# Grouping of the feature-tile pairs in the feed-forward down projection

A Trainium2 kernel in Tile, reviewed for correctness before it was run.

## The reference

~~~python
import math
import jax
import jax.numpy as jnp
from jax import lax
import numpy as np
D_MODEL = 1024
BATCH = 1
SEQ = 1024
DEPTH = 1
MEM_LEN = 256
MIX_W = 512
N_BRANCH = 3
CONV_K = 3
SB_HEADS = 8
SB_HEAD_DIM = MIX_W // SB_HEADS
SB_BLOCK = 128
RWKV_HEADS = 8
RWKV_HEAD = MIX_W // RWKV_HEADS
DECAY_LORA = 64
ICLR_LORA = 64
GATE_LORA = 128
VRES_LORA = 32
DECAY_SCALE = math.exp(-0.5)
CA_HEADS = 4
CA_HEAD_DIM = D_MODEL // CA_HEADS
FFN_DIM = 2816
FFN_CONV_K = 3
RMS_EPS = 1e-6
GN_EPS = 64e-5
CONV_COLS = 3 * MIX_W
SB_COLS = 3 * MIX_W
GATE_COLS = N_BRANCH * D_MODEL
RWKV_COLS = 3 * MIX_W + DECAY_LORA + ICLR_LORA + GATE_LORA
COMB_COLS = CONV_COLS + SB_COLS + GATE_COLS + RWKV_COLS
OFF_SB = CONV_COLS
OFF_GATE = OFF_SB + SB_COLS
OFF_RWKV = OFF_GATE + GATE_COLS
kernel_name = "hybrid_gated_conv_stickbreak_rwkv7_block"
def rms_norm(x, g):
    xf = x.astype(jnp.float32)
    y = xf * lax.rsqrt(jnp.mean(xf * xf, axis=-1, keepdims=True) + RMS_EPS)
    return (y * g.astype(jnp.float32)).astype(x.dtype)
def causal_dwconv(x, w):
    c = x.shape[-1]
    return lax.conv_general_dilated(
        x, w[:, None, :].astype(x.dtype), window_strides=(1,),
        padding=[(w.shape[0] - 1, 0)], dimension_numbers=("NWC", "WIO", "NWC"),
        feature_group_count=c)
def stick_breaking_attention(q, k, v):
    s_len, dh = q.shape[2], q.shape[3]
    scale = dh ** -0.5
    outs = []
    for i in range(s_len // SB_BLOCK):
        start, end = i * SB_BLOCK, (i + 1) * SB_BLOCK
        q_blk = q[:, :, start:end]
        k_blk, v_blk = k[:, :, :end], v[:, :, :end]
        z = jnp.einsum("bhqd,bhkd->bhqk", q_blk, k_blk).astype(jnp.float32) * scale
        q_pos = start + jnp.arange(SB_BLOCK)
        k_pos = jnp.arange(end)
        mask = k_pos[None, :] < q_pos[:, None]
        log_not = jnp.where(mask, jax.nn.log_sigmoid(-z), 0.0)
        suffix = lax.cumsum(log_not, axis=3, reverse=True) - log_not
        log_w = jax.nn.log_sigmoid(z) + suffix
        att = jnp.where(mask, jnp.exp(log_w), 0.0)
        outs.append(jnp.einsum("bhqk,bhkd->bhqd", att.astype(v.dtype), v_blk))
    return jnp.concatenate(outs, axis=2)
def rwkv7_time_mix(p, mu, w0, w_lora, a0, a_lora, g_lora, k_k, k_a, r_k, lnx_w, lnx_b,
                   v_first, v0, v_lora):
    b, s, _ = p.shape
    f32 = jnp.float32
    p = p.astype(f32)
    prev = jnp.pad(p, ((0, 0), (1, 0), (0, 0)))[:, :-1]
    p = p + mu.astype(f32) * (prev - p)
    w_ = MIX_W
    r, k, v = p[..., :w_], p[..., w_:2 * w_], p[..., 2 * w_:3 * w_]
    o = 3 * w_
    xw = p[..., o:o + DECAY_LORA]; o += DECAY_LORA
    xa = p[..., o:o + ICLR_LORA]; o += ICLR_LORA
    xg = p[..., o:o + GATE_LORA]; o += GATE_LORA
    log_decay = -DECAY_SCALE * jax.nn.sigmoid(w0 + jnp.tanh(xw) @ w_lora)
    a = jax.nn.sigmoid(a0 + xa @ a_lora)
    if v0 is None:
        v_first = v
    else:
        xv = p[..., o:o + VRES_LORA]
        v = v + (v_first - v) * jax.nn.sigmoid(v0 + xv @ v_lora)
    g = jax.nn.sigmoid(xg) @ g_lora
    def heads(t):
        return t.reshape(b, s, RWKV_HEADS, RWKV_HEAD)
    kk = heads(k * k_k)
    kk = kk / jnp.maximum(jnp.linalg.norm(kk, axis=-1, keepdims=True), 1e-12)
    k = k * (1.0 + (a - 1.0) * k_a)
    rh, kh, vh, ah, wh = heads(r), heads(k), heads(v), heads(a), heads(jnp.exp(log_decay))
    def step(state, inp):
        r_t, w_t, k_t, v_t, kk_t, a_t = inp
        sa = jnp.einsum("bhvk,bhk->bhv", state, kk_t)
        state = (state * w_t[:, :, None, :]
                 - sa[..., None] * (kk_t * a_t)[:, :, None, :]
                 + v_t[..., None] * k_t[:, :, None, :])
        return state, jnp.einsum("bhvk,bhk->bhv", state, r_t)
    xs = tuple(jnp.moveaxis(t, 1, 0) for t in (rh, wh, kh, vh, kk, ah))
    state0 = jnp.zeros((b, RWKV_HEADS, RWKV_HEAD, RWKV_HEAD), f32)
    _, out = lax.scan(step, state0, xs)
    out = jnp.moveaxis(out, 0, 1)
    mean = jnp.mean(out, axis=-1, keepdims=True)
    var = jnp.mean(jnp.square(out - mean), axis=-1, keepdims=True)
    out = ((out - mean) * lax.rsqrt(var + GN_EPS)).reshape(b, s, w_) * lnx_w + lnx_b
    bonus = (jnp.sum(rh * kh * r_k, axis=-1, keepdims=True) * vh).reshape(b, s, w_)
    return (out + bonus) * g, v_first
def hybrid_token_mixer(xn, w_comb, conv_w, mu_rwkv, w0, w_lora, a0, a_lora, g_lora, k_k, k_a,
                       r_k, lnx_w, lnx_b, branch_proj, gate_b, w_mix_out, v_first, vres):
    b, s, _ = xn.shape
    mu = mu_rwkv
    v0 = v_lora = None
    if vres is not None:
        w_vres, mu_vres, v0, v_lora = vres
        w_comb = jnp.concatenate([w_comb, w_vres], axis=1)
        mu = jnp.concatenate([mu_rwkv, mu_vres], axis=0)
    proj = xn @ w_comb
    c_b, c_c, c_x = jnp.split(proj[..., :OFF_SB], 3, axis=-1)
    y_conv = c_b * causal_dwconv(c_c * c_x, conv_w)
    q, k, v = jnp.split(proj[..., OFF_SB:OFF_GATE], 3, axis=-1)
    def to_heads(t):
        return t.reshape(b, s, SB_HEADS, SB_HEAD_DIM).transpose(0, 2, 1, 3)
    y_sb = stick_breaking_attention(to_heads(q), to_heads(k), to_heads(v))
    y_sb = y_sb.transpose(0, 2, 1, 3).reshape(b, s, MIX_W)
    y_rwkv, v_first = rwkv7_time_mix(proj[..., OFF_RWKV:], mu, w0, w_lora, a0, a_lora, g_lora,
                                     k_k, k_a, r_k, lnx_w, lnx_b, v_first, v0, v_lora)
    gates = jax.nn.sigmoid(
        proj[..., OFF_GATE:OFF_RWKV].reshape(b, s, N_BRANCH, D_MODEL).astype(jnp.float32)
        + gate_b).astype(xn.dtype)
    ys = jnp.stack([y_conv.astype(xn.dtype), y_sb.astype(xn.dtype), y_rwkv.astype(xn.dtype)],
                   axis=2)
    branches = jnp.einsum("bsnc,ncd->bsnd", ys, branch_proj)
    merged = jnp.einsum("bsnd,bsnd->bsd", gates, branches)
    return merged @ w_mix_out, v_first
def memory_cross_attention(hn, mem_n, wq, wkv, wo):
    b, s, _ = hn.shape
    m = mem_n.shape[1]
    q = (hn @ wq).reshape(b, s, CA_HEADS, CA_HEAD_DIM)
    k, v = jnp.split(mem_n @ wkv, 2, axis=-1)
    k = k.reshape(b, m, CA_HEADS, CA_HEAD_DIM)
    v = v.reshape(b, m, CA_HEADS, CA_HEAD_DIM)
    scores = jnp.einsum("bshd,bmhd->bhsm", q, k).astype(jnp.float32) * (CA_HEAD_DIM ** -0.5)
    probs = jax.nn.softmax(scores, axis=-1).astype(v.dtype)
    out = jnp.einsum("bhsm,bmhd->bshd", probs, v).reshape(b, s, D_MODEL)
    return out @ wo
def conv_ffn(hn, w_up, conv_w, conv_b, w_down):
    u = causal_dwconv(hn @ w_up, conv_w) + conv_b
    gate, val = jnp.split(u, 2, axis=-1)
    return (jax.nn.silu(gate) * val) @ w_down
def setup_inputs(seed: int = 0) -> dict:
    key = jax.random.key(seed)
    ks = iter(jax.random.split(key, 48))
    def nrm(shape, scale):
        return jax.random.normal(next(ks), shape, jnp.float32) * scale
    def gain(shape):
        return 1.0 + nrm(shape, 0.02)
    L, Lv, D, W, F = DEPTH, DEPTH - 1, D_MODEL, MIX_W, FFN_DIM
    return {
        "x": nrm((BATCH, SEQ, D), 1.0),
        "mem": nrm((BATCH, MEM_LEN, D), 1.0),
        "norm_mix": gain((L, D)),
        "w_comb": nrm((L, D, COMB_COLS), D ** -0.5),
        "conv_w": nrm((L, CONV_K, W), 0.5),
        "mu_rwkv": jax.random.uniform(next(ks), (L, RWKV_COLS), jnp.float32),
        "w0": 0.5 + nrm((L, W), 0.5),
        "w_lora": nrm((L, DECAY_LORA, W), 0.1),
        "a0": nrm((L, W), 0.3),
        "a_lora": nrm((L, ICLR_LORA, W), 0.1),
        "g_lora": nrm((L, GATE_LORA, W), GATE_LORA ** -0.5),
        "k_k": 1.0 + nrm((L, W), 0.1),
        "k_a": 1.0 + nrm((L, W), 0.1),
        "r_k": nrm((L, RWKV_HEADS, RWKV_HEAD), 0.1),
        "lnx_w": gain((L, W)),
        "lnx_b": nrm((L, W), 0.02),
        "w_vres": nrm((Lv, D, VRES_LORA), D ** -0.5),
        "mu_vres": jax.random.uniform(next(ks), (Lv, VRES_LORA), jnp.float32),
        "v0": nrm((Lv, W), 0.3),
        "v_lora": nrm((Lv, VRES_LORA, W), 0.1),
        "branch_proj": nrm((L, N_BRANCH, W, D), W ** -0.5),
        "gate_b": nrm((L, N_BRANCH, D), 0.01),
        "w_mix_out": nrm((L, D, D), D ** -0.5),
        "norm_ca": gain((L, D)),
        "norm_mem": gain((L, D)),
        "ca_wq": nrm((L, D, D), D ** -0.5),
        "ca_wkv": nrm((L, D, 2 * D), D ** -0.5),
        "ca_wo": nrm((L, D, D), D ** -0.5),
        "norm_ffn": gain((L, D)),
        "ffn_up": nrm((L, D, 2 * F), D ** -0.5),
        "ffn_conv_w": nrm((L, FFN_CONV_K, 2 * F), 0.5),
        "ffn_conv_b": nrm((L, 2 * F), 0.02),
        "ffn_down": nrm((L, F, D), F ** -0.5),
        "norm_final": gain((D,)),
    }
def reference(x, mem, norm_mix, w_comb, conv_w, mu_rwkv, w0, w_lora, a0, a_lora, g_lora, k_k,
              k_a, r_k, lnx_w, lnx_b, w_vres, mu_vres, v0, v_lora, branch_proj, gate_b,
              w_mix_out, norm_ca, norm_mem, ca_wq, ca_wkv, ca_wo, norm_ffn, ffn_up, ffn_conv_w,
              ffn_conv_b, ffn_down, norm_final):
    h = x
    v_first = None
    for l in range(DEPTH):
        vres = None if l == 0 else (w_vres[l - 1], mu_vres[l - 1], v0[l - 1], v_lora[l - 1])
        mix, v_first = hybrid_token_mixer(
            rms_norm(h, norm_mix[l]), w_comb[l], conv_w[l], mu_rwkv[l], w0[l], w_lora[l], a0[l],
            a_lora[l], g_lora[l], k_k[l], k_a[l], r_k[l], lnx_w[l], lnx_b[l], branch_proj[l],
            gate_b[l], w_mix_out[l], v_first, vres)
        h = h + mix
        h = h + memory_cross_attention(rms_norm(h, norm_ca[l]), rms_norm(mem, norm_mem[l]),
                                       ca_wq[l], ca_wkv[l], ca_wo[l])
        h = h + conv_ffn(rms_norm(h, norm_ffn[l]), ffn_up[l], ffn_conv_w[l], ffn_conv_b[l],
                         ffn_down[l])
    return rms_norm(h, norm_final)
_drawn_inputs = setup_inputs
def setup_inputs(seed=0):
    import zlib
    import numpy as np
    out = dict(_drawn_inputs(seed))
    spreads = {}
    factors = {'norm_mix': 2.794,
     'k_k': 8.0,
     'lnx_w': 8.0,
     'lnx_b': 8.0,
     'gate_b': 8.0,
     'norm_ca': 8.0,
     'norm_mem': 8.0,
     'norm_ffn': 5.396,
     'ffn_conv_b': 5.024,
     'norm_final': 2.842}
    for name, (base, spread) in spreads.items():
        noise = np.random.default_rng([zlib.crc32(name.encode()), seed]).standard_normal(out[name].shape)
        drawn = base * np.exp(spread * noise) if base else spread * noise
        out[name] = jnp.asarray(drawn.astype(out[name].dtype))
    for name, factor in factors.items():
        out[name] = (out[name] * factor).astype(out[name].dtype)
    return out
~~~

## The kernel before

This version deadlocked:

~~~text
DeadlockException: Deadlock detected!
Tile r_17913 (needed by I-18025, InstTensorTensor from kernel.py::1121) is waiting for a slot of tag 'r' (without tag= or offset=, a tile's tag is its name) of pool 'rawd' (bufs=18); all of that tag's slots are held by r_17887, r_17889, r_17891, r_17893, r_17895, r_17896, r_17898, r_17900, r_17902, r_17904, r_17905, r_17907, r_17909, r_17911, r_17914, r_17916, r_17918, r_17920.
If the tiles on a line above must be live at the same time, raise bufs= for their tag or give some of them another tag.
  line 1195, in kernel: with _tile.TileContext(nc) as tc:
~~~

Parts that the change does not touch are left out, as marked.

~~~python
import math
from contextlib import ExitStack
import concourse.bass as bass
import concourse.tile as tile
from concourse import mybir
from concourse.masks import make_identity
F32 = mybir.dt.float32
F32R = mybir.dt.float32r
AF = mybir.ActivationFunctionType
ALU = mybir.AluOpType
PSUM = bass.MemoryType.PSUM
DRAM = bass.MemoryType.DRAM
P = 128
D = 1024
T = 1024
KD = D // P
W = 512
MEM = 256
FF = 2816
NF = FF // P
NT = T // P
DS = math.exp(-0.5)
RMS_EPS = 1e-6
GN_EPS = 64e-5
OFF_SB = 3 * W
OFF_GATE = 6 * W
OFF_RWKV = OFF_GATE + 3 * D
SEG = 256
NSEG = T // SEG
CH = 64
CPS = SEG // CH
RIGHT = "right"
AX = mybir.AxisListType.X
FILL = "ggm" * 12 + "cccc"
FILL_R = 37
FILL_S = 2
MERGE = (0, 2, 1)
POOL_X = (4, 5, 6, 7)
POOL_T = ("t1", "t3", "t4")
AHEAD_TILES = 2
SGROUPS = (2, 3, 4)
RAWD = 18
OPD = 7
def hybrid_block(tc, A, out):
    nc = tc.nc
    v_, s_, g_, pe = nc.vector, nc.scalar, nc.gpsimd, nc.tensor
    dma = nc.sync.dma_start
    root = ExitStack()
    def pool(stack, name, bufs=1, space=None, side=None):
        kw = dict(name=name, bufs=bufs)
        if side is not None:
            kw["side"] = side
        if space is not None:
            kw["space"] = space
        if space is not DRAM:
            kw["reuse_waits"] = "tile"
        return stack.enter_context(tc.tile_pool(**kw))
    def f32(ap):
        return ap.bitcast(F32)
    with root:
        const = pool(root, "const")
        pd = pool(root, "pd", 2, PSUM)
        pq = pool(root, "pq", 4, PSUM)
        dram = pool(root, "dram", 1, DRAM)
        def PD():
            return pd.tile([P, 1024], F32, name="pd")
        def PQ():
            return pq.tile([P, 512], F32, name="pq")
        gate_d = dram.tile([3, KD, P, T], F32, name="gate_d")
        y_d = dram.tile([3, P, 4, T], F32, name="y_d")
        AR_d = dram.tile([NSEG, P, 4, CPS, 2, CH], F32, name="AR_d")
        BK_d = dram.tile([NSEG, P, 4, CPS, 2, CH], F32, name="BK_d")
        v_d = dram.tile([P, 4, T], F32, name="v_d")
        bon_d = dram.tile([P, 4, T], F32, name="bon_d")
        g_d = dram.tile([P, 4, T], F32, name="g_d")
        mk_d = dram.tile([P, 8, MEM], F32, name="mk_d")
        h_d = dram.tile([NT, P, D], F32, name="h_d")
        hid_d = dram.tile([NF, P, T], F32, name="hid_d")
        mv_d = dram.tile([P, 2, D], F32, name="mv_d")
        ident = const.tile([P, P], F32, name="ident")
        make_identity(nc, ident)
        mix = ExitStack()
        mcon = pool(mix, "mconst")
        bm = mcon.tile([P, P], F32, name="bm")
        v_.memset(bm, 0.0)
        v_.memset(bm[0:64, 0:64], 1.0)
        v_.memset(bm[64:128, 64:128], 1.0)
        gm = mcon.tile([P, P], F32, name="gm")
        g_.memset(gm, 1.0)
        for r0 in (0, 64):
            g_.affine_select(out=gm[r0:r0 + 64, 0:64], in_=gm[r0:r0 + 64, 0:64],
                             compare_op=ALU.is_gt, fill=0.0, base=0,
                             pattern=[[1, 64]], channel_multiplier=-1)
            g_.affine_select(out=gm[r0:r0 + 64, 64:128], in_=gm[r0:r0 + 64, 64:128],
                             compare_op=ALU.is_ge, fill=0.0, base=0,
                             pattern=[[1, 64]], channel_multiplier=-1)
        PC = mcon.tile([P, 4, 16], F32, name="PC")
        prm = mcon.tile([P, 78], F32, name="prm")
        prf = const.tile([P, 176], F32, name="prf")
        omm = mcon.tile([P, 14], F32, name="omm")
        prm_src = [("mu_rwkv", 0, 14), ("w0", 14, 4), ("a0", 18, 4), ("k_k", 22, 4),
                   ("k_a", 26, 4), ("r_k", 30, 4), ("lnx_w", 34, 4), ("lnx_b", 38, 4),
                   ("conv_w", 42, 12), ("gate_b", 54, 24)]
        OF = {n: o for n, o, _ in prm_src}
        def flat(ap):
            n = len(ap.shape)
            names = " ".join("abcd"[:n])
            return ap.rearrange(f"{names} -> ({names})") if n > 1 else ap
        def params():
            with tc.tile_pool(name="prow", bufs=1, reuse_waits="tile") as pr:
                rows = pr.tile([78, P], F32, name="rows")
                for n, o, r in prm_src:
                    dma(rows[o:o + r, :], flat(A[n]).rearrange("(r p) -> r p", p=P))
                ps = PQ()
                pe.transpose(out=ps[:, 0:78], in_=rows, identity=ident[0:78, 0:78])
                s_.copy(prm, ps[:, 0:78])
                v_.tensor_scalar(omm, prm[:, 0:14], -1.0, 1.0, ALU.mult, ALU.add)
                cw = A["ffn_conv_w"][0]
                for half in range(2):
                    rf = pr.tile([88, P], F32, name=f"rf{half}")
                    if half == 0:
                        dma(rf, cw[0:2].rearrange("k (r p) -> (k r) p", p=P))
                    else:
                        dma(rf[0:44, :], cw[2].rearrange("(r p) -> r p", p=P))
                        dma(rf[44:88, :], A["ffn_conv_b"][0].rearrange("(r p) -> r p", p=P))
                    ps = PQ()
                    pe.transpose(out=ps[:, 0:88], in_=rf, identity=ident[0:88, 0:88])
                    s_.copy(prf[:, half * 88:half * 88 + 88], ps[:, 0:88])
        def col(name, j):
            return prm[:, OF[name] + j:OF[name] + j + 1]
        def bcast_row(pl, ap, name):
            t = pl.tile([P, D], F32, name=name)
            dma(t, ap.to_broadcast([P, D]))
            return t
        def rsqrt(pl, v, n):
            r = pl.tile([P, n], F32, name="rs", bufs=4)
            t = pl.tile([P, n], F32, name="rt", bufs=4)
            s_.activation(t, v, AF.Sqrt)
            v_.reciprocal(r, t)
            v_.tensor_tensor(t, r, r, ALU.mult)
            v_.tensor_tensor(t, t, v, ALU.mult)
            v_.tensor_scalar(t, t, -0.5, 1.5, ALU.mult, ALU.add)
            v_.tensor_tensor(r, r, t, ALU.mult)
            return r
        def rms(pl, xt, junk=None):
            if junk is None:
                junk = pl.tile([P, D], F32, name="junk")
            ss = pl.tile([P, 1], F32, name="ss", bufs=4)
            s_.activation(junk, xt, AF.Square, accum_out=ss)
            v_.tensor_scalar(ss, ss, 1.0 / D, RMS_EPS, ALU.mult, ALU.add)
            return rsqrt(pl, ss, 1)
        def norm_T(pl, xts, gb, hi, lo, ahead=1, on_pool=()):
            ready = []
            for i in range(len(xts) + ahead):
                if i < len(xts):
                    if i in on_pool:
                        xg = pl.tile([P, D], F32, name="xg", bufs=2)
                        g_.tensor_tensor(xg, xts[i], gb, ALU.mult)
                    else:
                        xg = None
                    ready.append((xg, rms(pl, xts[i])))
                if i < ahead:
                    continue
                t = i - ahead
                xg, rs = ready.pop(0)
                xs = pl.tile([P, D], F32, name="xs", bufs=2)
                if xg is None:
                    v_.scalar_tensor_tensor(xs, xts[t], rs, gb, ALU.mult, ALU.mult)
                else:
                    v_.tensor_scalar(xs, xg, rs, None, ALU.mult)
                for b in range(2):
                    ps = PQ()
                    for j in range(4):
                        pe.transpose(out=ps[:, j * P:(j + 1) * P],
                                     in_=xs[:, (4 * b + j) * P:(4 * b + j + 1) * P],
                                     identity=ident)
                    p3 = ps.rearrange("p (j t) -> p j t", j=4)
                    o = (slice(None), slice(4 * b, 4 * b + 4), slice(t * P, (t + 1) * P))
                    s_.copy(hi[o], p3)
                    v_.tensor_tensor(lo[o], p3, f32(hi[o]), ALU.subtract)
        def split_tile(pl, src, shape, lo_e="dve", tag="w", parts=2, rbufs=3):
            lo = pl.tile(shape, F32R, name=tag + "l")
            hi = pl.tile(shape, F32R, name=tag + "h")
            n = shape[1] // parts
            for q in range(parts):
                sl = slice(q * n, (q + 1) * n)
                raw = pl.tile([P, n] + list(shape[2:]), F32, name=tag + "r", bufs=rbufs)
                with tc.high_priority(offset=400):
                    dma(raw, src[:, sl])
                with tc.high_priority(offset=100):
                    s_.copy(hi[:, sl], raw)
                    (v_ if lo_e == "dve" else g_).tensor_tensor(lo[:, sl], raw, f32(hi[:, sl]),
                                                                ALU.subtract)
            return hi, lo
        def dense_fm(ps, wh, wl, xh, xl, nk, kw, half_outer=False):
            def three(k, h):
                o = ps[:, h * 512:(h + 1) * 512]
                pe.matmul(o, wh(k), xh(k, h), start=k == 0, stop=False)
                pe.matmul(o, wh(k), xl(k, h), start=False, stop=False)
                pe.matmul(o, wl(k), xh(k, h), start=False, stop=k == nk - 1)
            if half_outer:
                for h in range(2):
                    for k in range(nk):
                        three(k, h)
            else:
                for k in range(nk):
                    for h in range(2):
                        o = ps[:, h * 512:(h + 1) * 512]
                        pe.matmul(o, wh(k), xh(k, h), start=k == 0, stop=False)
                        pe.matmul(o, wh(k), xl(k, h), start=False, stop=False)
                    for h in range(2):
                        o = ps[:, h * 512:(h + 1) * 512]
                        pe.matmul(o, wl(k), xh(k, h), start=False, stop=k == nk - 1)
        xst = ExitStack()
        xnp = pool(xst, "xn", side=RIGHT)
        xn_hi = xnp.tile([P, KD, T], F32R, name="xn_hi")
        xn_lo = xnp.tile([P, KD, T], F32R, name="xn_lo")
        w_comb = A["w_comb"][0].rearrange("(k p) c -> p k c", p=P)
        def proj(pl, c0, half_outer=False, **kw):
            wh, wl = split_tile(pl, w_comb[:, :, c0:c0 + P], [P, KD, P], **kw)
            ps = PD()
            dense_fm(ps, lambda k: wh[:, k, :], lambda k: wl[:, k, :],
                     lambda k, h: xn_hi[:, k, h * 512:(h + 1) * 512],
                     lambda k, h: xn_lo[:, k, h * 512:(h + 1) * 512], KD, None, half_outer)
            return ps
        wf = pool(mix, "wf", 2)
        mst = ExitStack()
        mnp = pool(mst, "memn", side=RIGHT)
        mT = mnp.tile([P, KD, MEM], F32R, name="mT_hi")
        mTl = mnp.tile([P, KD, MEM], F32R, name="mT_lo")
        with tc.tile_pool(name="start", bufs=1, reuse_waits="tile") as sp:
            xts = [sp.tile([P, D], F32, name="xt", bufs=8) for _ in range(NT)]
            with tc.high_priority(offset=500):
                for i in range(NT):
                    dma(xts[i], A["x"][0, i * P:(i + 1) * P, :])
                    if i == 0:
                        gb = bcast_row(sp, A["norm_mix"][0:1, :], "gb")
            norm_T(sp, xts, gb, xn_hi, xn_lo, 1, POOL_X)
            params()
            gb = bcast_row(sp, A["norm_mem"][0:1, :], "gbm")
            xts = [sp.tile([P, D], F32, name="xt", bufs=8) for _ in range(2)]
# ... lines 242 to 244 left out
        def bcast_T(pl, vals, tag):
            bc = pl.tile([P, T], F32, name=tag).rearrange("p (a b) -> p a b", b=64)
            s_.copy(bc, vals[:, 0:16][:, :, None].to_broadcast([P, 16, 64]))
            return bc
        with ExitStack() as st:
            wp = wf
            kp = pool(st, "kp", 1)
            raw = kp.tile([P, T], F32, name="k")
# ... lines 253 to 256 left out
            def stacked(r0, tag):
                hi = kp.tile([P, W], F32R, name=tag + "h")
                lo = kp.tile([P, W], F32R, name=tag + "l")
# ... lines 260 to 266 left out
            gwh = kp.tile([P, W], F32R, name="gwh")
            gwl = kp.tile([P, W], F32R, name="gwl")
            s_.copy(gwh, gw)
            v_.tensor_tensor(gwl, gw, f32(gwh), ALU.subtract)
            bmr = kp.tile([P, P], F32R, name="bmr")
            v_.tensor_copy(bmr, bm)
            rm = kp.tile([P, T], F32, name="rm")
            v_.memset(rm, 1.0)
            v_.memset(rm[:, ::CH], 0.0)
            def shifted(c, idx, tag, bufs=1, half_outer=False):
                ps = proj(wp, OFF_RWKV + c * P, half_outer)
                t = kp.tile([P, T], F32, name=tag, bufs=bufs)
# ... lines 279 to 284 left out
            xw = kp.tile([P, T], F32R, name="xw")
            xa = kp.tile([P, T], F32R, name="xa")
# ... lines 287 to 292 left out
            xgh = kp.tile([P, T], F32R, name="rkh")
            xgl = kp.tile([P, T], F32R, name="rkl")
# ... lines 295 to 303 left out
            for p in range(4):
                cs_ = slice(p * P, (p + 1) * P)
                gt = kp.tile([P, T], F32, name="gt", bufs=2)
# ... lines 307 to 309 left out
            for p in range(4):
                cs_ = slice(p * P, (p + 1) * P)
                sg = kp.tile([P, T], F32, name="sg")
                small(lambda t, ps: s_.activation(sg[:, t], ps, AF.Sigmoid, bias=col("w0", p)),
                      (ww[0][:, cs_], xw), (ww[1][:, cs_], xw))
                a = kp.tile([P, T], F32, name="a", bufs=2)
                small(lambda t, ps: s_.activation(a[:, t], ps, AF.Sigmoid, bias=col("a0", p)),
                      (wa[0][:, cs_], xa), (wa[1][:, cs_], xa))
                cs = kp.tile([P, T], F32, name="cs")
# ... lines 319 to 321 left out
                Pt = kp.tile([P, T], F32, name="Pt")
# ... lines 323 to 325 left out
                AR = kp.tile([P, 16, 2, CH], F32, name="AR")
                BK = kp.tile([P, 16, 2, CH], F32, name="BK")
# ... lines 328 to 330 left out
                kkr = kp.tile([P, T], F32, name="kkr")
                s_.activation(kkr, k, AF.Identity, scale=col("k_k", p))
                nv = kp.tile([P, 16], F32, name="nv", bufs=2)
                for hf in range(2):
# ... lines 335 to 339 left out
                    sq = kp.tile([P, 8, 64], F32, name="sq", bufs=2)
                    s_.activation(sq.rearrange("p a t -> p (a t)"), ps, AF.Square)
                    v_.reduce_sum(out=nv[:, 8 * hf:8 * hf + 8], in_=sq, axis=AX)
                nr = kp.tile([P, 16], F32, name="nr", bufs=2)
                s_.activation(nr, nv, AF.Sqrt)
                v_.tensor_scalar(nr, nr, 1e-30, None, ALU.max)
                ni = kp.tile([P, 16], F32, name="ni", bufs=2)
# ... lines 347 to 373 left out
                rk = kp.tile([P, T], F32, name="bc")
                v_.scalar_tensor_tensor(rk, r, col("r_k", p), k, ALU.mult, ALU.mult)
                rkh = kp.tile([P, T], F32R, name="rkh")
                rkl = kp.tile([P, T], F32R, name="rkl")
# ... lines 378 to 381 left out
                bon = kp.tile([P, T], F32, name="gt", bufs=2)
# ... lines 383 to 386 left out
        def conv_tile(j):
            ps = proj(wf, W + j * P, lo_e="pool")
            u = ftp.tile([P, T], F32, name="ft")
# ... lines 390 to 392 left out
            t = ftp.tile([P, T], F32, name="ft")
# ... lines 394 to 401 left out
        def gate_tile(n, j):
            ps = proj(wf, OFF_GATE + n * D + j * P, lo_e="pool")
            t = ftp.tile([P, T], F32, name="ft")
# ... lines 405 to 407 left out
        def mem_k_tile(c):
# ... lines 409 to 415 left out
            t = ftp.tile([P, T], F32, name="ft")
            s_.copy(t[:, 0:MEM], o)
            dma(mk_d[:, c, :], t[:, 0:MEM])
        def mem_v_tile(c):
# ... lines 420 to 431 left out
            t = ftp.tile([P, T], F32, name="ft")
# ... lines 433 to 443 left out
        with ExitStack() as st:
            rp = pool(st, "rp", 1)
            S = rp.tile([P, 4, P], F32, name="S", bufs=2)
            v_.memset(S, 0.0)
            def group_norm(yt, t0):
                tk = slice(t0, t0 + P)
                mn = rp.tile([P, 8], F32, name="mn", bufs=2)
# ... lines 451 to 453 left out
                sq = rp.tile([P, 8, 64], F32, name="sqb")
                s_.activation(sq, yt, AF.Square)
                nv = rp.tile([P, 8], F32, name="nv", bufs=2)
# ... lines 457 to 465 left out
                bon = rp.tile([P, 4, P], F32, name="bon")
                dma(bon, bon_d[:, :, tk])
                gt = rp.tile([P, 4, P], F32, name="gt")
                dma(gt, g_d[:, :, tk])
                z = rp.tile([P, 4, P], F32, name="z")
# ... lines 471 to 476 left out
            for s in range(NSEG):
                t0 = s * SEG
                AR = rp.tile([P, 4, CPS, 2, CH], F32, name="ARs")
                dma(AR.rearrange("p a c x t -> p (a c x t)"),
                    AR_d[s].rearrange("p a c x t -> p (a c x t)"))
                BK = rp.tile([P, 4, CPS, 2, CH], F32, name="BKs")
                dma(BK.rearrange("p a c x t -> p (a c x t)"),
                    BK_d[s].rearrange("p a c x t -> p (a c x t)"))
                v3 = rp.tile([P, 4, SEG + CH], F32, name="v3")
# ... lines 486 to 490 left out
                G = rp.tile([P, CPS, 8, P], F32, name="G")
# ... lines 492 to 503 left out
                n_d = dram.tile([2, 32, 32, 32], F32, name=f"n_d{s}")
                y3_d = dram.tile([3, 32, 32, 32], F32, name=f"y3_d{s}")
# ... lines 506 to 509 left out
                N = rp.tile([64, 32, 32], F32, name="slv", bufs=3)
                dma(N.rearrange("s i t -> s (i t)"), n_d.rearrange("b s i t -> (b s) (i t)"))
                Y = rp.tile([64, 32, 32], F32, name="slv", bufs=3)
                g_.memset(Y, 0.0)
                g_.memset(Y.rearrange("s i t -> s (i t)")[:, ::33], 1.0)
                for j in range(31, 0, -1):
                    n = 32 - j
                    tm = rp.tile([64, 256], F32, name="tm", bufs=2)
# ... lines 518 to 521 left out
                YT = rp.tile([32, 32, 32], F32, name="slv", bufs=3)
# ... lines 523 to 525 left out
                Y11T = rp.tile([32, 32, 32], F32, name="slv", bufs=3)
                dma(Y11T, y3_d[2].rearrange("s i t -> i s t"))
                Y22 = rp.tile([32, 32, 32], F32, name="slv", bufs=3)
# ... lines 529 to 533 left out
                Am = rp.tile([32, 32, 32], F32, name="slv", bufs=3)
# ... lines 535 to 550 left out
                for c in range(CPS):
                    BKT = rp.tile([P, 4, P], F32, name="BKT", bufs=2)
# ... lines 553 to 557 left out
                    UV = rp.tile([P, 8, 64], F32, name="UV", bufs=2)
# ... lines 559 to 563 left out
                    PCm = rp.tile([P, 4, P], F32, name="PCm")
# ... lines 565 to 574 left out
                    X = rp.tile([64, 8, 64], F32, name="X", bufs=2)
# ... lines 576 to 586 left out
                    S2 = rp.tile([P, 4, P], F32, name="S", bufs=2)
# ... lines 588 to 596 left out
                    if c % 2 == 0:
                        yt = rp.tile([P, 8, 64], F32, name="yt", bufs=2)
                    r0 = 64 * (c % 2)
                    s_.copy(yt[r0:r0 + 64].rearrange("p a t -> p (a t)"), po[0:64])
                    S = S2
# ... lines 602 to 605 left out
        with ExitStack() as st:
# ... lines 607 to 611 left out
            def branch_y(yp, rpool, tag, n):
                yh = yp.tile([P, 4, T], F32R, name="yh")
                yl = yp.tile([P, 4, T], F32R, name="yl")
                for k in range(4):
                    yr = rpool.tile([P, T], F32, name=tag)
# ... lines 617 to 620 left out
            def branch(n, j, y, wpool, rpool, tag):
# ... lines 622 to 625 left out
                gt = rpool.tile([P, T], F32, name=tag)
# ... lines 627 to 633 left out
            def sb_proj(p):
                pp = sps[p % 2]
                ps = proj(wp, OFF_SB + 1024 + p * P)
                vf = sp.tile([P, T], F32, name="vf")
                s_.copy(vf, ps)
                vt = pp.tile([P, 8, 2, 2, 64], F32R, name="vt")
# ... lines 640 to 651 left out
                for h in range(2):
                    a0, b0 = 64 * h, 64 - 64 * h
                    t = pp.tile([P, T], F32R, name="ks", bufs=2)
# ... lines 655 to 659 left out
                for h in range(2):
                    a0, b0 = 64 * h, 64 - 64 * h
                    t = pp.tile([P, T], F32R, name="qh", bufs=2)
                    u = pp.tile([P, T], F32R, name="ql", bufs=2)
# ... lines 664 to 694 left out
            def weighted(p, h, m, Zs, vt, yo):
                po = PQ()
                for jj in range(m + 1):
# ... lines 698 to 703 left out
                    ah = sp.tile([P, 512], F32R, name="ah", bufs=3)
                    al = sp.tile([P, 512], F32R, name="al", bufs=3)
# ... lines 706 to 715 left out
                tp = sp.tile([P, 256], F32, name="tp", bufs=2)
# ... lines 717 to 725 left out
            def sb_att(p, vt, ks, qh, ql):
                yo = sp.tile([P, T], F32, name="yo", bufs=1)
                for h in range(2):
                    for m in range(4):
                        Zs = []
                        for i in (2 * m, 2 * m + 1):
                            Z = sp.tile([P, T], F32, name="Z", bufs=4)
                            B = sp.tile([P, T], F32, name="B", bufs=2)
# ... lines 734 to 748 left out
            h = [hp.tile([P, D], F32, name=f"h{i}") for i in range(NT)]
# ... lines 750 to 755 left out
            acc = [accp.tile([P, T], F32, name=f"acc{j}") for j in range(KD)]
# ... lines 757 to 791 left out
        with ExitStack() as st:
# ... lines 793 to 795 left out
            def merged(j):
# ... lines 797 to 799 left out
                mh = ap.tile([P, T], F32R, name="mh")
                ml = ap.tile([P, T], F32R, name="ml")
# ... lines 802 to 813 left out
        with ExitStack() as st:
# ... lines 815 to 817 left out
            hh = hnp.tile([P, KD, T], F32R, name="hn_hi")
            hl = hnp.tile([P, KD, T], F32R, name="hn_lo")
# ... lines 820 to 829 left out
            def q_proj(hd):
                q = []
                for dt in range(2):
# ... lines 833 to 839 left out
                    qh = ap.tile([P, T], F32R, name="qh")
                    ql = ap.tile([P, T], F32R, name="ql")
# ... lines 842 to 845 left out
            def attend(hd, q):
                c2 = slice(2 * hd, 2 * hd + 2)
                kr = cp.tile([P, 2, MEM], F32, name="kvr", bufs=2)
                dma(kr, mk_d[:, c2, :])
                mk = cp.tile([P, 2, MEM], F32R, name="mk_hi", bufs=2)
                mkl = cp.tile([P, 2, MEM], F32R, name="mk_lo", bufs=2)
                s_.copy(mk, kr)
                v_.tensor_tensor(mkl, kr, f32(mk), ALU.subtract)
                vr = cp.tile([P, 2, 256], F32, name="kvr", bufs=2)
                dma(vr, mv_d[:, :, hd * 256:(hd + 1) * 256])
                mv = cp.tile([P, 2, 256], F32R, name="mv_hi", bufs=2)
                mvl = cp.tile([P, 2, 256], F32R, name="mv_lo", bufs=2)
# ... lines 858 to 860 left out
                for dt in range(2):
                    oh = op.tile([P, T], F32R, name="oh")
                    ol = op.tile([P, T], F32R, name="ol")
                    o.append((oh, ol))
                def softmax(i2):
                    ps = PQ()
                    e = cp.tile([P, 512], F32, name="e", bufs=2)
# ... lines 868 to 875 left out
                    mx = cp.tile([P, 2], F32, name="mx", bufs=4)
                    v_.reduce_max(out=mx, in_=ps.rearrange("p (x m) -> p x m", x=2), axis=AX)
                    v_.tensor_scalar(mx, mx, -1.0 / 16, None, ALU.mult)
                    sm = cp.tile([P, 2], F32, name="sm", bufs=4)
# ... lines 880 to 912 left out
                for i2 in range(4):
                    if i2 % 2 == 0:
                        pT = [cp.tile([P, 2, 512], F32R, name=f"pT{x}") for x in range(2)]
# ... lines 916 to 932 left out
            X = {n: [xc.tile([P, 4, 512], F32R, name=f"{n}{x}") for x in range(2)]
# ... lines 934 to 974 left out
        with fst as st:
            up = A["ffn_up"][0].rearrange("(k p) c -> p k c", p=P)
            wp = pool(st, "wu")
            wpt = [wp.tile([P, 2, 4, P], F32R, name="wp", bufs=10)]
            def raw(kh, c):
                t = wp.tile([P, 4, P], F32, name="raw", bufs=6)
# ... lines 981 to 983 left out
            def wsum(x, y, op):
                t = wp.tile([P, 4, P], F32, name="ws", bufs=3)
# ... lines 986 to 988 left out
            def parts(src):
                t = wpt.pop() if wpt else wp.tile([P, 2, 4, P], F32R, name="wp", bufs=10)
# ... lines 991 to 1047 left out
        with ExitStack() as st:
# ... lines 1049 to 1054 left out
            def final(i):
                ot = rp.tile([P, D], F32, name="r")
                v_.scalar_tensor_tensor(ot, h[i], rms(hp2, h[i]), gbf, ALU.mult, ALU.mult)
                dma(out[0, i * P:(i + 1) * P, :], ot)
            def residual(i):
                t = rp.tile([P, D], F32, name="r")
                dma(t, h_d[i])
                g_.tensor_tensor(h[i], h[i], t, ALU.add)
            def load(src, raw=None):
                raw = rp.tile([P, T], F32, name="r") if raw is None else raw
# ... lines 1065 to 1072 left out
            def whole(raw, pl, tag="p", **kw):
                t = pl.tile([P, 2, T], F32R, name=tag, **kw)
                return split(t[:, 0], t[:, 1], raw)
            def sums(f):
                f2 = NF // 2 + f
                a1, b1, a2, b2 = load(hid_d[f]), load(down[f]), load(hid_d[f2]), load(down[f2])
                st1 = rp.tile([P, T], F32, name="r")
# ... lines 1080 to 1082 left out
            def operand(a, b):
                t = ap.tile([P, 4, 512], F32R, name="p")
                return split(t[:, 0], t[:, 1], a) + split(t[:, 2], t[:, 3], b)
            def fused(fs):
# ... lines 1087 to 1106 left out
                L, R = slice(0, 512), slice(512, 1024)
# ... lines 1108 to 1111 left out
                for t, ps in product(ops):
                    x = hp2.tile([P, 512], F32, name="u", bufs=4)
# ... lines 1114 to 1138 left out
                for t, ps in product(ops):
                    x = hp2.tile([P, 512], F32, name="v", bufs=2)
# ... lines 1141 to 1168 left out
            f = 1
            for gn in SGROUPS:
                fused(range(f, f + gn))
                f += gn
            last = [x for k in range(f, n2) for x in (k, n2 + k)]
            direct(last, after=final)
_INS = ['x', 'mem', 'norm_mix', 'w_comb', 'conv_w', 'mu_rwkv', 'w0', 'w_lora', 'a0', 'a_lora',
# ... lines 1176 to 1178 left out
_OUTS = [((1, T, D), 'float32')]
def kernel(**inputs):
# ... lines 1181 to 1187 left out
    for name in _INS:
        a = _np.ascontiguousarray(inputs[name])
        arrays[f"in_{name}_dram"] = a
        args[name] = nc.dram_tensor(f"in_{name}_dram", a.shape, _mybir.dt.from_np(a.dtype),
                                    kind="ExternalInput").ap()
    outs = [nc.dram_tensor(f"out_{i}_dram", shape, _mybir.dt.from_np(_np.dtype(dtype)),
# ... lines 1194 to 1199 left out
~~~

## The change

The down projection takes its 22 feature tiles as 11 pairs: direct products at the ends, and fused groups in the middle that combine raw tiles before multiplying. The change divides the nine middle pairs into three groups of three, where they were two, three and four. Each group's raw tiles and sum tiles should then fit the 18-slot `r` ring of pool `rawd`. Some slots are left over to prefetch the next group, and the arithmetic stays as it was.

~~~diff
--- before.py
+++ after.py
@@ -37,9 +37,9 @@
 MERGE = (0, 2, 1)
 POOL_X = (4, 5, 6, 7)
 POOL_T = ("t1", "t3", "t4")
 AHEAD_TILES = 2
-SGROUPS = (2, 3, 4)
+SGROUPS = (3, 3, 3)
 RAWD = 18
 OPD = 7
 def hybrid_block(tc, A, out):
     nc = tc.nc
~~~

## The check

The check is the build for the chip, then a run in the instruction-level simulator with its race detector on. The run must end, and the outputs must be finite and agree with the reference within bounds. The ways it can end:

A. it passes
B. a data race: two accesses to the same memory (SBUF, PSUM or DRAM) that nothing orders, a PSUM bank conflict among them
C. a semaphore race: a wait that different increments can meet, or an increment or clear that is not ordered with a wait and can change what the wait sees
D. deadlock or hang: instructions wait on each other for ever, whether the build finds the cycle, the simulator stops, or the run times out
E. NaN or inf turns up in an output or on the way
F. wrong values: finite, but they differ from the reference by more than the check allows
G. a read of memory that was never written or still holds another tile's data, or an access out of bounds
H. the build refuses the kernel: no space, an operand or instruction that the hardware rules do not allow, or a check of the builder such as low-precision accumulation
I. the chip stops the program with an error

## The review, before the run

**Slots of `r` (highest risk).** `sums(f)` makes four loads, `load(hid_d[f]), load(down[f]), load(hid_d[f2]), load(down[f2])`, and then `st1 = rp.tile([P, T], F32, name="r")`. That is five `r` tiles per pair.

The tile numbers in the deadlock message fit this count. Numbers 17887, 17889, 17891 and 17893 are loads, and 17895 is the sum tile. The next number, 17896, follows at once, so the sum tile is not written inside `sums`. Its first write is in `fused`, near line 1121.

The four pairs in the message are numbered without a gap, so they are the group of four. The first writes run as 16 loads and then the sum tiles. Slots 17 and 18 go to 17895 and 17904, and 17913 finds none. That group needs up to 20 slots and has 18.

A group of three needs 12 loads and 3 sum tiles, 15 in all. This leaves three slots.

**Prefetch by the next group.** The next group's loads come later in the code, and tiles of one tag are first written in code order. They can therefore take only the three slots left after the current group's sum tiles have theirs. They cannot starve `st1`.

The old log supports this. Every slot was held by the group of four, so the earlier group of three had taken and released all its `r` tiles under the same `RAWD = 18`. That also covers any further `r` use in the elided part of `fused`.

**Other users of `r`.** `residual` and `final` each take one tile, which is freed after one add or one store. Even inside a group of three, one such tile gives 16 of 18. The first group is now three pairs instead of two, so this position is new, but a tile of `residual` is freed after one add.

**Slots of `p`.** `operand` puts the hi and lo parts of both factors in one `[P, 4, 512]` tile. If one such tile per pair stays live through a product, a group of three needs three of `OPD = 7`. The largest group before needed four. The direct ends call for about four. No limit is tightened.

**Coverage.** `f` starts at 1, and the groups are 1–3, 4–6 and 7–9, with partners 12–14, 15–17 and 18–20. The loop leaves `f = 10`, and `last` is `[10, 21]`, exactly as before because both tuples sum to nine. With 0 and 11 taken before the loop, no tile is lost or counted twice. The call for 0 and 11 is in an elided part.

**PSUM.** A product's accumulation chain now runs over three pairs in every group. The Trainium skill's page "PSUM — Partial Sum Buffer" asks that the first matmul of a chain clear the written bits. If the flag follows the position within `ops`, any group length works. `product` is elided, but the old tuple already used three different lengths. The output tile and its bank do not depend on the length.

**Order between engines.** Loads from `hid_d`, the adds on `h[i]` and the PSUM reads are ordered by the tile framework's tracking. No manual semaphore appears in the visible code.

**Space.** `rawd` is 18 × 4 KiB and the operand ring 7 × 8 KiB per partition. Neither constant changed, and the old build got past pool placement to slot scheduling.

**Numerics.** The sums of raw tiles are fp32, and operands are split into hi and lo `F32R` parts. Regrouping changes only the order of additions. Values should move by rounding noise.

**Least trusted place.** The body of `fused`, lines 1087–1160, is mostly hidden. The old build's slot scheduling stopped in its third group, so the scheduling of `direct(last, after=final)` and the simulator run have no evidence from that version. A fault there would not come from the regrouping.

Chances: A 80%, B 4%, C 1%, D 6%, E 1%, F 4%, G 2%, H 2%, I 0%.

Forecast: A

## The result

The version passed the check.

## Why

**The earlier try decides the slot question.** The failed build names tag `r` of pool `rawd`, 18 slots. The visible allocations are four loads in `a1, b1, a2, b2 = load(hid_d[f]), load(down[f]), load(hid_d[f2]), load(down[f2])` and then `st1 = rp.tile([P, T], F32, name="r")`. That is five tiles per pair.

The tile numbers repeat that pattern. Loads are 17887, 17889, 17891 and 17893, with sum tile 17895; loads 17896 to 17902, sum tile 17904; loads 17905 to 17911, sum tile 17913; loads 17914 to 17920. Four pairs in a row with no gap fit the last group of `(2, 3, 4)`.

**Waiter and holders in code order.** By `tile()` call, 17913 stands before 17914 to 17920. By first write it stands after them: they already hold slots, and tiles of one tag are first written in code order. Its write is I-18025 at line 1121, inside `fused` and after the header of the first `for t, ps in product(ops):`.

So every holder precedes the waiter: 16 loads and two sum tiles, exactly 18. The third sum tile waits for one of them to be released. The release would have to come from readers that had not yet been scheduled. Those readers are in elided lines.

**Why three per group fits.** Twelve loads and three sum tiles make 15 of 18. The next group's loads are first written later, so they get only what is left and cannot take a slot ahead of a sum tile of the current group. On this reading, the earlier build also got a group of three past the `r` ring: when it stopped, none of that group's `r` tiles held a slot. The version with three groups of three then built and ran to the end.

**Coverage.** `f = 1` and `f += gn` over `(3, 3, 3)` give pairs 1–3, 4–6 and 7–9 and leave `f = 10`, as `(2, 3, 4)` would have. With `n2` at 11, as `NF // 2` suggests, `last` is again `[10, 21]`. The passing comparison with the reference supports this.

**Order and accumulation.** Loads, sums, adds into `h[i]` and PSUM reads are ordered by the framework. The race detector was on in the passing run and reported nothing. The group length probably sets how many products one chain collects, but `product` is elided.

**Slips that would break it (not run).** With groups of three and `RAWD = 14`, the 12 loads and two sum tiles would fill the ring, and the third sum tile should stand where 17913 stood. Any order of the tuple that keeps a four needs up to 20 slots and should stop the same way. A tuple summing to ten would leave `last` empty if `n2` is 11, so `direct(last, after=final)` would get no operands. A tuple summing to less than nine should lose no tile, because `last` takes the rest.

**Not settled.** The evidence does not show which readers held the 16 loads, or how many `p` tiles a group keeps live against `OPD = 7`. It does not show whether the three spare slots buy any overlap. Reading the numbers as one running counter is an inference, though the count, the error and the pass agree.

## On a chip

No chip run is shown, so the pass leaves the build's timing and numeric results on hardware open, including the `F32R` products. The Trainium skill's page "PSUM — Partial Sum Buffer" says a wrongly opened accumulation group gives wrong numbers without an error on the chip, so a chip run should also be compared with the reference.

## The review in hindsight

The forecast was right. The deciding step was reading the tile numbers: "The next number, 17896, follows at once, so the sum tile is not written inside `sums`." With the unbroken numbering of the four pairs, that put all loads of a group ahead of its sum tiles; five tiles per pair gave up to 20 slots for four pairs against 15 for three. The second useful step was seeing that the earlier group of three no longer held any slot, which turned the failed log into evidence for the new tuple.

One argument was weaker than it looked. For the `p` ring the review wrote "The largest group before needed four." and concluded "No limit is tightened." The old build stopped inside the group of four, so that group had never been shown to fit `OPD = 7`. The sounder support was already in the review's own reading of the log: the group of three had released its raw tiles, so the scheduling of their readers had got through with `OPD = 7`. The conclusion does not change.

The 6% left for a deadlock was fair, since most of the body of `fused` is elided and the new first and third positions of a group of three had no earlier run.

## What to carry to other kernels

The holder list of the failed build, with the waiting tile, helps to make that count and can show whether earlier groups had already released their slots; tiles not yet reached are not in it. Then check that the new group sizes still cover the same range of indices. Do not treat a limit as proven by a group that the failed build never finished.
